# A change to a kernel

A Trainium2 kernel in raw Bass. Each change is traced through the code before it is run; then its result is given, and at the end why.

## The inputs

From the reference program:

~~~python
D_MODEL = 1024
BATCH = 1
SEQ = 128
DEPTH = 1
DEC_BATCH = 1
DEC_SEQ = 256
PAST_LEN = 128
GRID_W = 64
D_MIX = D_MODEL
D_RNN = D_MIX // 2
D_FOURIER = D_MIX - D_RNN
RNN_HEADS = 8
RNN_HEAD_DIM = D_RNN // RNN_HEADS
CONV_W = 4
CONV_LEFT = 2
RG_C = 8.0
FOURIER_GROUPS = 4
FOURIER_GROUP_DIM = D_FOURIER // FOURIER_GROUPS
D_IN = 2 * D_RNN + D_FOURIER
N_GROUPS = 4
EXPERTS_PER_GROUP = 4
N_EXPERTS = N_GROUPS * EXPERTS_PER_GROUP
TOP_K = 2
D_EXPERT = D_MODEL // 2
ALPHA = (2.0 * DEPTH) ** 0.25
BETA = (8.0 * DEPTH) ** -0.25
LN_EPS = 1e-5
N_MOD = 6
kernel_name = "hybrid_rglru_fnet_hmoe_flow_step"
~~~

The reference program's inputs, by name, type and shape:

~~~text
x_prompt: float32 [1, 128, 1024]
x_sample: float32 [1, 256, 1024]
state_rglru: float32 [1, 1, 2, 512]
c: float32 [1, 1024]
c_ctx: float32 [1024]
ln_in_g: float32 [1024]
ln_in_b: float32 [1024]
w_ada: float32 [1, 1024, 6144]
b_ada: float32 [1, 6144]
w_in: float32 [1, 1024, 1536]
conv_w: float32 [1, 4, 512]
conv_b: float32 [1, 512]
rg_wa: float32 [1, 2, 8, 64, 64]
rg_ba: float32 [1, 2, 512]
rg_wi: float32 [1, 2, 8, 64, 64]
rg_bi: float32 [1, 2, 512]
rg_lam: float32 [1, 2, 512]
fn_w: float32 [1, 4, 128, 128]
fn_b: float32 [1, 512]
w_out: float32 [1, 1024, 1024]
ln1_g: float32 [1, 1024]
ln1_b: float32 [1, 1024]
router_g_w: float32 [1, 1024, 4]
router_g_b: float32 [1, 4]
router_e_w: float32 [1, 1024, 16]
router_e_b: float32 [1, 16]
ex_w_gate: float32 [1, 16, 1024, 512]
ex_w_up: float32 [1, 16, 1024, 512]
ex_w_down: float32 [1, 16, 512, 1024]
ln2_g: float32 [1, 1024]
ln2_b: float32 [1, 1024]
~~~

## The kernel

This version passes the check below. Parts that the changes do not touch are left out, as marked.

~~~python
from contextlib import ExitStack
import numpy as np
import concourse.bass as bass
from concourse import mybir
F32 = mybir.dt.float32
F32R = mybir.dt.float32r
BF16 = mybir.dt.bfloat16
I32 = mybir.dt.int32
ALU = mybir.AluOpType
ACT = mybir.ActivationFunctionType
AX = mybir.AxisListType
P = 128
D = 1024
# ... lines 14 to 17 left out
NT = TOK // P
# ... lines 19 to 21 left out
NE = 16
# ... lines 23 to 27 left out
ALPHA = 2.0 ** 0.25
# ... lines 29 to 39 left out
CAP = P
PASSES = TOK // CAP
NSLOT = 2 * TOK
HS = NSLOT // 2
XCOL = NSLOT + CAP
NU = 3 * NE
LAST = NE - 1
# ... lines 47 to 59 left out
B_BA, B_BI, B_LAM, B_ST, B_FB, NB = 0, 8, 16, 24, 32, 36
SH1, SC1, G1, SH2, SC2, G2 = range(6)
def constants():
# ... lines 63 to 68 left out
    for pb in range(PASSES):
        c[:, C_ROW + 1 + pb] = np.arange(P) + pb * CAP
# ... lines 71 to 92 left out
def build(nc, t):
    ctx = ExitStack()
    with ctx:
# ... lines 96 to 103 left out
        xn = at("xn", o, [P, NT, D])
# ... lines 105 to 123 left out
        stat = keep("stat", [P, NT, 16])
# ... lines 125 to 149 left out
        assert end <= base + nc.sbuf_bytes_remaining
# ... lines 151 to 155 left out
        assert 12288 + KD // 2 * XCOL * 4 <= 26624 and KD // 2 * XCOL * 4 <= 16384
        xs = [at("xs0", A0 + 26624, [P, KD, CAP]), at("xs1", A0 + 30720, [P, KD, CAP])]
        sg = at("sg", A0 + 34816, [P, FE])
        hid = at("hid", A0 + 36864, [P, FE])
        hTs = at("hTs", A0 + 38912, [P, KF, CAP])
        selT = [at("selT0", A0 + 40960, [P, TOK], F32R), at("selT1", A0 + 70016, [P, TOK], F32R)]
        y12 = at("y12", A0 + 43008, [P, NT, D])
# ... lines 163 to 168 left out
        g2r = at("g2r", rows0 + 4 * D * 4, [P, 2, D])
        ln2 = at("ln2", rows0 + 6 * D * 4, [P, 2, D])
        hT = at("hT", B0, [P, KD, W])
        mixT = at("mixT", B0 + 6272, [P, CR, TOK])
        FTs = at("FTs", B0 + KD * W * 4, [P, 2, TOK])
        rtmp = at("rtmp", B0 + KD * W * 4, [P, 2, W])
        assert KD * W * 4 + 2 * W * 4 <= RB and 6272 + CR * TOK * 4 <= KD * W * 4 and B0 + RB == rows0
        o = B0 + RB
        gr = at("gr", o, [P, CR, W]); o += CR * W * 4
        xf = at("xf", o, [P, FG, W]); o += FG * W * 4
        Z = at("Z", o, [P, 2, NT, 2 * P]); o += 2 * NT * 2 * P * 4
        dft = at("dft", o, [P, NDFT]); o += NDFT * 4
        fnw = at("fnw", o, [P, FG, P]); o += FG * P * 4
        hfb = at("hfb", o, [P, 2, W]); o += 2 * W * 4
        assert o <= end
        rows = at("rows", rows0, [P, 8, D])
        o = A0
        gtmp = at("gtmp", o, [P, 3, 4, W])
        pos = at("pos", o, [P, 2, D])
        o += max(3 * 4 * W * 4, 2 * D * 4)
        xc = at("xc", o, [P, CR, W]); o += CR * W * 4
        xpad = at("xpad", o, [P, CR, XW + 1]); o += CR * (XW + 1) * 4
        lnin = at("lnin", o, [P, 2, D])
        wbd = at("wbd", o, [P, 16, P]); o += 16 * P * 4
        assert o <= B0, (o, B0)
        yfs = at("yfs", A0, [P, CR, TOK])
        rowA = at("rowA", B0 + 2 * RB, [P, P])
        rowB = at("rowB", B0 + 2 * RB + P * 4, [P, P])
        PS = ctx.enter_context(nc.psum_tensor("PS", [P, 8, 512], F32))
        s = {n: sem(n) for n in (
            "const_in iota_in rowA_in rowB_in lnin_in wbd_in smallw_in ln1_in ln2_in rtr_in cols_ps "
            "cols_sb cond_done zeroed ln_xhat xT_ps xT_sb mrow_sb modT_ps mod_sb h_done win_ps win_sb "
            "conv_done gate_ps gate_act rec_v mult_done q_done ta_done sq_done scan_done gelu_t gelu_th "
            "gelu_done yr_done z_ps z_sb f_ps f_sb yf_ps yf_sb row_ps row_sb mix_ps x1n "
            "x1_done h2_done mod2_done h2hi h2lo h2T_ps h2T_sb lg_ps assign_done rank_ps route_done "
            "pos_pool p1_used state_done st_ps st_row st_out tri_done dve_step act_step pool_step "
            "pw_done selA_done sel_done prow_ps prow_sb disp_ps disp_sb tail0 io_done comb_done "
# ... lines 206 to 212 stand in the diff
        ring_in = [sem(f"ring_in{k}") for k in range(SLOTS)]
        def unit3(buf, n=512):
            return buf[:, :].rearrange("p (k n) -> p k n", n=n)
        def need(eng, name, value):
            if isinstance(value, int) and value <= 0:
                return
            eng.wait_ge(s[name], value)
        def p1_loaded(eng, u):
            slot = (u + 1) % RING
            eng.wait_ge(ring_in[slot], 16 * ((u + 1) // RING + (slot > 0)))
        block = ctx.enter_context(nc.Block())
        ada = t["w_ada"][0].rearrange("(k p) n -> p k n", p=P)
        win = t["w_in"][0].rearrange("(k p) n -> p k n", p=P)
        wout = t["w_out"][0].rearrange("(k p) n -> p k n", p=P)
        p1_units = ([(ada, SH1 * D), (ada, SC1 * D), (win, 0), (ada, SH1 * D + 512), (ada, SC1 * D + 512)]
                    + [(win, 1024), (win, 512)]
                    + [(ada, G1 * D), (ada, G1 * D + 512), (ada, SH2 * D), (ada, SH2 * D + 512),
                       (ada, SC2 * D), (ada, SC2 * D + 512)]
                    + [(wout, 0), (wout, 512)] + [(ada, G2 * D), (ada, G2 * D + 512)])
        WIN_UNIT = [2, 5, 6]
        used_before = {RING: 1, RING + 1: 2, RING + 2: 5, RING + 3: 5}
        GATE_WITHIN = {5: 1, 6: 3, 7: 4, 8: 6}
        GATE_AFTER = {4: 0, 5: 2, 7: 5, 8: 7}
        ADA = [(SH1, 0), (SC1, 0), (SH1, 1), (SC1, 1), (G1, 0), (G1, 1), (SH2, 0), (SH2, 1), (SC2, 0), (SC2, 1),
               (G2, 0), (G2, 1)]
        ADA_GROUPS = [2, 4, 6, 10, 12]
        ADA_UNIT = [0, 1, 3, 4, 7, 8, 9, 10, 11, 12, 15, 16]
        ADA_COUNT = [1, 2, 3, 4, 8, 9, 10, 11, 12, 13, 16, 17]
        ABANK = [6, 6, 4, 6] + [6, 4] * 3 + [6, 6]
        experts = [
            t["ex_w_gate"][0].rearrange("e (k p) n -> p e k n", p=P),
            t["ex_w_up"][0].rearrange("e (k p) n -> p e k n", p=P),
            t["ex_w_down"][0].rearrange("e (k p) n -> p e k n", p=P),
        ]
        ring_base = [sum(1 for u in range(NP1) if (u + 1) % RING == k) if k < RING else 0 for k in range(SLOTS)]
        def unit(e, j):
            if j < 2:
                return j if e == 0 else 3 * e - 1 + j
            return min(3 * e + 4, NU - 1)
        order = sorted((unit(e, j), e, j) for e in range(NE) for j in range(3))
        def loaded(eng, v):
            eng.wait_ge(ring_in[v % SLOTS], 16 * (ring_base[v % SLOTS] + v // SLOTS + 1))
        def weights(v, n=512):
            return unit3(ring[v % SLOTS], n)
        def used(eng, v):
            need(eng, "unit_used", v + 1)
        def tokens_of(eng, e):
            return eng.value_load(cnt[0:1, 1 + e:2 + e], min_val=0, max_val=TOK)
        def fork(eng, n, few, many):
            with eng.If(n > HALF):
                many()
            with eng.Else():
                few()
        def most_of(eng):
            return eng.value_load(cnt[0:1, 0:1], min_val=0, max_val=TOK)
        def overflow(eng, most, body):
            with eng.If(most > CAP):
                with eng.Fori(1, PASSES) as pb:
                    with eng.If(most > pb * CAP):
                        with eng.Fori(0, NE) as e:
# ... lines 273 to 279 stand in the diff
        def y_parts(e):
            return (yh2, yl2) if e == LAST else (yh, yl)
        @block.sync
        def _(sp):
            for i in range(NT):
                tokens = t["x_prompt"][0] if i == 0 else t["x_sample"][0, (i - 1) * P:i * P]
                sp.dma_start(xn[:, i, :], tokens).then_inc(x_in[i], 16)
                if i > 0:
                    sp.dma_start(pos[:, i - 1, :], t["pos"][(i - 1) * P:i * P]).then_inc(pos_in[i - 1], 16)
            for u, (src, c0) in enumerate(p1_units):
                if u >= RING:
                    sp.wait_ge(s["p1_used"], used_before.get(u, u + 1 - RING))
                sp.dma_start(unit3(ring[(u + 1) % RING]), src[:, :, c0:c0 + 512]).then_inc(ring_in[(u + 1) % RING], 16)
                if u == 6:
                    sp.wait_ge(s["zeroed"], 1)
                    for gi, n in enumerate(("rg_wa", "rg_wi")):
                        for h in range(2):
                            sp.dma_start(wbd[64 * h:64 * h + 64, 8 * gi:8 * gi + 8, 64 * h:64 * h + 64],
                                         t[n][0].rearrange("d (c q) i j -> q i (d c) j", q=2)[h]).then_inc(s["wbd_in"], 16)
                    sp.dma_start(fnw[:, :, :], t["fn_w"][0].rearrange("g i j -> i g j")).then_inc(s["smallw_in"], 16)
                    sp.dma_start(dft[:, :], t["dft"]).then_inc(s["smallw_in"], 16)
                if u == 12:
                    sp.dma_start(cst[:, C_IOTA:], t["const"][:, C_IOTA:]).then_inc(s["iota_in"], 16)
            for v, e, j in order:
                if v < RING:
                    sp.wait_ge(s["p1_used"], NP1 + 1 - RING + v)
                elif v < SLOTS:
                    sp.wait_ge(s["x1_done"], NT)
                else:
                    sp.wait_ge(s["unit_used"], v - SLOTS + 1)
                sp.dma_start(weights(v, D if j == 2 else 512), experts[j][:, e]).then_inc(ring_in[v % SLOTS], 16)
            sp.wait_ge(s["unit_used"], NU - SLOTS + 1)
            for r, n in enumerate(("ln2_g", "ln2_b")):
                sp.dma_start(ln2[:, r, :], t[n].partition_broadcast(P)).then_inc(s["ln2_in"], 16)
            sp.wait_ge(s["route_done"], 1)
            most = most_of(sp)
            def again(k, pb, e):
                sp.wait_ge(s["ov_acc"], k * NT + 1)
                for j in range(3):
                    sp.dma_start(unit3(ring[j], D if j == 2 else 512),
# ... lines 320 to 326 stand in the diff
        @block.scalar
        def _(act):
            n_step = [0]
            def root(n):
                i = n % NT
                act.wait_ge(s["var_done"], n + 1)
                act.activation(stat[:, i, 13:14], stat[:, i, 13:14], ACT.Sqrt).then_inc(s["root_done"], 1)
            def link(ins):
                n_step[0] += 1
                ins.then_inc(s["act_step"], 1)
                act.wait_ge(s["act_step"], n_step[0])
            act.dma_start(rowA[0:NA, :], t["colsA"]).then_inc(s["rowA_in"], 16)
            act.dma_start(cst[:, 0:C_IOTA], t["const"][:, 0:C_IOTA]).then_inc(s["const_in"], 16)
            act.dma_start(rowB[0:NB, :], t["colsB"]).then_inc(s["rowB_in"], 16)
            act.wait_ge(s["cols_sb"], 1)
            for q, c0 in enumerate((A_CTX, A_C)):
                act.activation(cond[:, :, q], cols[:, c0:c0 + KD], ACT.Exp, scale=-1.0).then_inc(s["cond_done"], 1)
            act.activation(spl[:, 0, :], cols[:, NA + B_LAM:NA + B_LAM + 8], ACT.Abs).then_inc(s["act_step"], 1)
            n_step[0] += 1
            act.wait_ge(s["act_step"], n_step[0])
            act.activation(spl[:, 1, :], spl[:, 0, :], ACT.Exp, scale=-1.0).then_inc(s["cond_done"], 1)
            def ada_rows(n):
                act.wait_ge(s["p1_used"], ADA_COUNT[n])
                need(act, "modT_ps", n)
                act.copy(mrow[:, :], PS[:, ABANK[n], :]).then_inc(s["mrow_sb"], 1)
            def x_cols(i):
                if i == 0:
                    act.wait_ge(s["zeroed"], 3)
                for hf in range(2):
                    act.wait_ge(s["xT_ps"], 2 * i + hf + 1)
                    act.copy(hT[:, 4 * hf:4 * hf + 4, TC[i]:TC[i] + P],
                             PS[:, 2 * i + hf, :].rearrange("p (k n) -> p k n", n=P)).then_inc(s["xT_sb"], 1)
            root(0)
            x_cols(0)
            root(1)
            x_cols(1)
# ... lines 363 to 393 left out
            for w in range(12):
# ... lines 395 to 404 left out
                elif w < 8:
# ... lines 406 to 470 left out
            def x_in(e):
# ... lines 472 to 483 left out
                def many():
                    act.copy(dst[:, 0:KD // 2, :], xTa[:, :, bass.ds(off, CAP)])
                    act.copy(dst[:, KD // 2:, :], xTb[:, :, bass.ds(off, CAP)]).then_inc(s["xs_ready"], 1)
# ... lines 487 to 503 left out
            def y_out(e):
                used(act, unit(e, 2))
                if e < LAST:
# ... lines 507 to 517 left out
            def g2_copy(n):
                if n == 0:
                    used(act, unit(NE - 2, 0))
                act.wait_ge(s["g2_ps"], n + 1)
                act.copy(g2r[:, n // 2, (n % 2) * 512:(n % 2 + 1) * 512], PS[:, 7, :]).then_inc(s["g2_sb"], 1)
# ... lines 523 to 537 left out
            most = most_of(act)
            def again(k, pb, e):
                off = act.value_load(cnt[0:1, bass.ds(pb * NE + e + 1 + NE, 1)], min_val=0, max_val=NSLOT)
                act.wait_ge(s["ov_acc"], k * NT + 1)
                act.copy(xs[0][:, 0:KD // 2, :], xTa[:, :, bass.ds(off, CAP)])
                act.copy(xs[0][:, KD // 2:, :], xTb[:, :, bass.ds(off, CAP)]).then_inc(s["ov_xs"], 1)
# ... lines 544 to 549 left out
            overflow(act, most, again)
# ... lines 551 to 553 left out
        def _(dve):
            n_step = [0]
            n_norm = [0]
            def step(ins):
                n_step[0] += 1
                ins.then_inc(s["dve_step"], 1)
            def link(ins):
                step(ins)
                dve.wait_ge(s["dve_step"], n_step[0])
            def norm_var(x, st):
                step(dve.bn_stats(st[:, 0:6], x[:, 0:512]))
                link(dve.bn_stats(st[:, 6:12], x[:, 512:1024]))
                link(dve.bn_aggr(st[:, 12:14], st[:, 0:12].rearrange("p (a b) -> p a b", b=6)))
                dve.tensor_scalar(st[:, 13:14], st[:, 13:14], LN_EPS, None, ALU.add).then_inc(s["var_done"], 1)
            def norm_root(st):
                n_norm[0] += 1
                dve.wait_ge(s["root_done"], n_norm[0])
                link(dve.reciprocal(st[:, 13:14], st[:, 13:14]))
            def norm_stats(x, st):
                norm_var(x, st)
                norm_root(st)
# ... lines 575 to 585 left out
            for i in range(NT):
                dve.wait_ge(x_in[i], 16)
                if i > 0:
                    dve.wait_ge(pos_in[i - 1], 16)
                    link(dve.tensor_tensor(xn[:, i, :], xn[:, i, :], pos[:, i - 1, :], ALU.add))
                norm_stats(xn[:, i, :], stat[:, i, :])
                dve.tensor_scalar(xn[:, i, :], xn[:, i, :], stat[:, i, 12:13], stat[:, i, 13:14],
                                  ALU.subtract, ALU.mult).then_inc(s["ln_xhat"], 1)
# ... lines 594 to 615 left out
            def modulate(hf):
# ... lines 617 to 629 left out
                for k in range(k0, k0 + 4):
                    for q, (c0, n) in enumerate(SEG):
                        last = dve.tensor_scalar(hT[:, k, c0:c0 + n], hT[:, k, c0:c0 + n], cmod[:, 0, k, q:q + 1],
                                                 cmod[:, 1, k, q:q + 1], ALU.mult, ALU.add)
                    last.then_inc(s["h_done"], 1)
# ... lines 635 to 638 left out
            for c in range(CR):
                dve.wait_ge(s["win_sb"], c + 1)
                for k in range(4):
# ... lines 642 to 645 left out
                    elif k < 3:
# ... lines 647 to 651 left out
            for b in range(2):
# ... lines 653 to 662 left out
                for it in range(4 * b, 4 * b + 4):
                    c, d = it // 2, it % 2
                    for n, (c0, m) in enumerate(SEG):
                        st = cols[:, NA + B_ST + 4 * d + c:NA + B_ST + 4 * d + c + 1] if n else 0.0
# ... lines 667 to 669 left out
                        sc_ = dve.tensor_tensor_scan(h_, a_, b_, st, ALU.mult, ALU.add)
# ... lines 671 to 674 left out
                    dve.wait_ge(s["dve_step"], n_step[0])
# ... lines 676 to 691 left out
            for c in range(CR):
# ... lines 693 to 696 left out
                dve.wait_ge(s["dve_step"], n_step[0])
                dve.nop().then_inc(s["yr_done"], 1)
# ... lines 699 to 710 left out
            for i in range(NT):
                link(dve.tensor_tensor(xn[:, i, :], xn[:, i, :], lnin[:, 0, :], ALU.mult))
                step(dve.tensor_tensor(xn[:, i, :], xn[:, i, :], lnin[:, 1, :], ALU.add))
            dve.wait_ge(s["row_sb"], 2)
            dve.wait_ge(s["dve_step"], n_step[0])
            def low_part(i):
                dve.wait_ge(s["h2hi"], i + 1)
                dve.wait_ge(s["h2_done"], i + 1)
                dve.tensor_tensor(h2L[:, i, :], tts[i], h2H[:, i, :].bitcast(F32), ALU.subtract).then_inc(s["h2lo"], 1)
            for i in range(NT):
# ... lines 721 to 724 left out
                x, m = xn[:, i, :], tts[i]
                link(dve.tensor_tensor(m, PS[:, 2 * i:2 * i + 2, :].rearrange("p a n -> p (a n)"),
                                       rows[:, 1 if i else 0, :], ALU.mult))
                link(dve.scalar_tensor_tensor(out=x, in0=x, scalar=ALPHA, in1=m, op0=ALU.mult, op1=ALU.add))
                norm_var(x, stat[:, i, :])
# ... lines 730 to 732 left out
                step(dve.scalar_tensor_tensor(out=m, in0=x, scalar=stat[:, i, 12:13], in1=rows[:, 2 + q, :],
                                              op0=ALU.subtract, op1=ALU.mult))
                norm_root(stat[:, i, :])
                dve.scalar_tensor_tensor(out=m, in0=m, scalar=stat[:, i, 13:14], in1=rows[:, 4 + q, :],
                                         op0=ALU.mult, op1=ALU.add).then_inc(s["h2_done"], 1)
                dve.tensor_scalar(x, x, stat[:, i, 12:13], stat[:, i, 13:14], ALU.subtract, ALU.mult)\
# ... lines 739 to 761 left out
            link(dve.tensor_tensor(rt[:, 5, :, 0:NG], gl, wide(rs[:, 0, :], NG), ALU.subtract))
# ... lines 763 to 773 left out
            dve.tensor_tensor(rs[:, 4, :], rs[:, 2, :], rs[:, 1, :], ALU.subtract).then_inc(s["assign_done"], 1)
            link(dve.tensor_tensor_scan(rt[:, 3].rearrange("p i e -> p (i e)"), cst[:, C_SEG:C_SEG + NT * NE],
                                        rt[:, 4].rearrange("p i e -> p (i e)"), 0.0, ALU.mult, ALU.add))
            dve.tensor_tensor(before16[:, :, :], rt[:, 3], rt[:, 4], ALU.subtract).then_inc(s["assign_done"], 1)
# ... lines 778 to 783 left out
            dve.wait_ge(s["dve_step"], n_step[0] - 1)
            step(dve.tensor_reduce(pw[:, 0, :], rt[:, 3], AX.X, ALU.add))
            step(dve.tensor_reduce(pw[:, 1, :], rt[:, 4], AX.X, ALU.add))
            dve.wait_ge(s["dve_step"], n_step[0])
            dve.nop().then_inc(s["pw_done"], 1)
# ... lines 789 to 812 left out
            for pb in range(PASSES):
                step(dve.tensor_scalar(cnt[:, 1 + NE + pb * NE:1 + NE + (pb + 1) * NE], off, float(pb * CAP),
                                       float(NSLOT), ALU.add, ALU.min))
            dve.wait_ge(s["dve_step"], n_step[0])
            dve.nop().then_inc(s["route_done"], 1)
# ... lines 818 to 861 left out
                    dve.tensor_scalar(seltmp[:, :], Prow[:, 0, :], io[:, q, e:e + 1], None, ALU.is_equal)\
                        .then_inc(s["selA2"], 1)
                    dve.wait_ge(s["selA2"], e + 1)
                    dve.scalar_tensor_tensor(out=selT[e % 2][:, :], in0=Prow[:, 1, :], scalar=io[:, q, e:e + 1],
                                             in1=seltmp[:, :], op0=ALU.is_equal, op1=ALU.add).then_inc(s["selT_done"], 1)
                fork(dve, counts[e], lambda: rows_of(0), lambda: rows_of(1))
            def y_low(e):
                dve.wait_ge(s["yh_done"], e + 1)
                high, low = y_parts(e)
                fork(dve, counts[e],
                     lambda: dve.tensor_tensor(low[:, 0:512], PS[:, 3, :], high[:, 0:512].bitcast(F32), ALU.subtract)
                     .then_inc(s["yl_done"], 1),
                     lambda: dve.tensor_tensor(low[:, :], PS[:, 3:5, :].rearrange("p a n -> p (a n)"),
                                               high[:, :].bitcast(F32), ALU.subtract).then_inc(s["yl_done"], 1))
            def gather(e, i):
                dve.wait_ge(s["c_ps"], NT * e + i + 1)
                b = c_banks(e, i)
                src = PS[:, b:b + 2, :].rearrange("p a n -> p (a n)")
                if e == 0:
                    dve.tensor_scalar(y12[:, i, :], src, comb[:, i, e:e + 1], None, ALU.mult).then_inc(s["acc_done"], 1)
                else:
                    dve.wait_ge(s["acc_done"], NT * (e - 1) + i + 1)
                    dve.scalar_tensor_tensor(out=y12[:, i, :], in0=src, scalar=comb[:, i, e:e + 1], in1=y12[:, i, :],
                                             op0=ALU.mult, op1=ALU.add).then_inc(s["acc_done"], 1)
            def settle(i):
                m = y12[:, i, :]
                if i == 0:
                    dve.wait_ge(s["g2_sb"], 4)
                dve.wait_ge(s["acc_done"], NT * (LAST - 1) + i + 1)
                link(dve.tensor_tensor(m, m, g2r[:, 1 if i else 0, :], ALU.mult))
                step(dve.scalar_tensor_tensor(out=m, in0=xn[:, i, :], scalar=ALPHA, in1=m, op0=ALU.mult, op1=ALU.add))
            def gather_z(e, i):
                b = c_banks(e, i)
                dve.wait_ge(s["c_ps"], NT * e + i + 1)
                dve.wait_ge(s["dve_step"], n_step[0])
                dve.scalar_tensor_tensor(out=gsum[:, :], in0=PS[:, b:b + 2, :].rearrange("p a n -> p (a n)"),
# ... lines 898 to 903 stand in the diff
            for e in range(LAST):
                silu(e + 1)
                if e:
                    gather(e - 1, 0)
                hidden(e + 1)
                choose(e)
                if e:
                    gather(e - 1, 1)
                if e == LAST - 1:
                    choose(LAST)
                y_low(e)
# ... lines 915 to 931 stand in the diff
                                         op0=ALU.add, op1=ALU.mult).then_inc(s["ov_silu"], 1)
                dve.wait_ge(s["ov_silu"], k + 1)
                dve.wait_ge(s["ov_u"], k + 1)
                dve.scalar_tensor_tensor(out=hid[:, :], in0=sg[:, :], scalar=0.5, in1=PS[:, 1, :],
                                         op0=ALU.mult, op1=ALU.mult).then_inc(s["ov_hid"], 1)
                row = io[:, bass.ds(pb + 1, 1), bass.ds(e, 1)].rearrange("p a b -> p (a b)")
                dve.tensor_scalar(seltmp[:, :], Prow[:, 0, :], row, None, ALU.is_equal).then_inc(s["ov_selA"], 1)
                dve.wait_ge(s["ov_selA"], k + 1)
                dve.scalar_tensor_tensor(out=selT[0][:, :], in0=Prow[:, 1, :], scalar=row,
                                         in1=seltmp[:, :], op0=ALU.is_equal, op1=ALU.add).then_inc(s["ov_sel"], 1)
                dve.wait_ge(s["ov_yh"], k + 1)
                dve.tensor_tensor(yl[:, :], PS[:, 3:5, :].rearrange("p a n -> p (a n)"),
                                  yh[:, :].bitcast(F32), ALU.subtract).then_inc(s["ov_yl"], 1)
                for i in range(NT):
                    dve.wait_ge(s["ov_c"], k * NT + i + 1)
                    dve.wait_ge(s["ov_acc"], k * NT + i + 1)
                    dve.scalar_tensor_tensor(out=gsum[:, :], in0=PS[:, 5:7, :].rearrange("p a n -> p (a n)"),
                                             scalar=comb[:, i, bass.ds(e, 1)], in1=g2r[:, 1 if i else 0, :],
# ... lines 950 to 971 stand in the diff
            def link(ins):
                n_step[0] += 1
                ins.then_inc(s["pool_step"], 1)
                pool.wait_ge(s["pool_step"], n_step[0])
            pool.memset(wbd[:, :, :], 0.0).then_inc(s["zeroed"], 1)
            pool.memset(cond32[:, :, :], 0.0).then_inc(s["zeroed"], 1)
            pool.memset(xpad[:, :, 0:2], 0.0)
            pool.memset(xpad[:, :, 2 + W:XW], 0.0)
            pool.memset(hT[:, :, SEQ:SEQ + 3], 0.0)
            pool.memset(hT[:, :, W - 1:W], 0.0).then_inc(s["zeroed"], 1)
            def q_item(it):
                pool.wait_ge(s["gate_act"], it + 1)
                g = gtmp[:, 1, it % 4]
                link(pool.tensor_scalar(g, g, 1.0, None, ALU.add))
                pool.tensor_tensor(g, g, xc[:, it // 2, :], ALU.mult).then_inc(s["q_done"], 1)
            pool.wait_ge(s["conv_done"], CR)
            for it in range(8):
                q_item(it)
            for c in range(CR):
                tg, g = xpad[:, c, 0:W], gr[:, c, :]
                pool.wait_ge(s["win_sb"], 8 + c + 1)
                link(pool.tensor_tensor(tg, g, g, ALU.mult))
                link(pool.tensor_scalar(tg, tg, 0.044715, 1.0, ALU.mult, ALU.add))
                pool.tensor_tensor(tg, tg, g, ALU.mult).then_inc(s["gelu_t"], 1)
                pool.wait_ge(s["gelu_th"], c + 1)
                link(pool.tensor_scalar(tg, tg, 1.0, None, ALU.add))
                pool.tensor_tensor(g, g, tg, ALU.mult).then_inc(s["gelu_done"], 1)
            pool.dma_start(wr[:, :, 0:NG], t["router_g_w"][0].rearrange("(k p) n -> p k n", p=P)).then_inc(s["rtr_in"], 16)
            pool.dma_start(wr[:, :, NG:], t["router_e_w"][0].rearrange("(k p) n -> p k n", p=P)).then_inc(s["rtr_in"], 16)
            pool.dma_start(rb[:, 0:NG], t["router_g_b"].partition_broadcast(P)).then_inc(s["rtr_in"], 16)
            pool.dma_start(rb[:, NG:], t["router_e_b"].partition_broadcast(P)).then_inc(s["rtr_in"], 16)
            pool.wait_ge(s["ln1_in"], 32)
            for i in range(NT):
                pool.wait_ge(s["x1n"], i + 1)
                link(pool.tensor_tensor(xn[:, i, :], xn[:, i, :], rows[:, 6, :], ALU.mult))
                pool.tensor_tensor(xn[:, i, :], xn[:, i, :], rows[:, 7, :], ALU.add).then_inc(s["x1_done"], 1)
            pool.wait_ge(s["st_row"], 1)
            pool.dma_start(t["new_state"], strow[0:2 * CR, :]).then_inc(s["st_out"], 16)
            pool.wait_ge(s["st_out"], 16)
            pool.wait_ge(s["lg_ps"], 1)
# ... lines 1012 to 1017 stand in the diff
            pe.wait_ge(s["const_in"], 16)
            pe.wait_ge(s["rowA_in"], 16)
            pe.transpose(PS[:, 0, 0:NA], rowA[0:NA, :], cst[0:NA, C_ID:C_ID + NA])
            pe.wait_ge(s["rowB_in"], 16)
            pe.transpose(PS[:, 0, NA:NA + NB], rowB[0:NB, :], cst[0:NB, C_ID:C_ID + NB]).then_inc(s["cols_ps"], 1)
            def ada_sums(n, u):
                p1_loaded(pe, u)
                w = unit3(ring[(u + 1) % RING])
                if n == 2:
                    pe.wait_ge(s["xT_sb"], 6)
                elif n == 5:
                    pe.wait_ge(s["mrow_sb"], 4)
                elif n:
                    pe.wait_ge(s["mrow_sb"], {1: 1, 3: 2, 4: 4}.get(n, n - 1 if n < 10 else n))
                for k in range(KD):
                    j = k % 4
                    mm = pe.matmul(PS[32 * j:32 * j + 32, ABANK[n], :], cond32[:, k, :], w[:, k, :],
                                   start=(k < 4), stop=(k >= 4))
                mm.then_inc(s["p1_used"], 1)
            def ada_cols(n):
                c0 = ADA[n][0] * KD + 4 * ADA[n][1]
                if n in ADA_GROUPS:
                    pe.wait_ge(s["mod_sb"], n)
                pe.wait_ge(s["mrow_sb"], n + 1)
                for q in range(4):
                    mm = pe.matmul(PS[:, 7, 2 * (c0 + q):2 * (c0 + q) + 2], mrow[:, q * P:(q + 1) * P],
                                   cst[:, C_SUM:C_SUM + 2], start=True, stop=True)
                mm.then_inc(s["modT_ps"], 1)
            pe.wait_ge(s["cond_done"], 6)
            def x_cols(i):
                pe.wait_ge(s["ln_xhat"], i + 1)
                if i == 0:
                    pe.wait_ge(s["cols_sb"], 1)
                for k in range(KD):
                    mm = pe.transpose(PS[:, 2 * i + k // 4, (k % 4) * P:(k % 4 + 1) * P], xn[:, i, k * P:(k + 1) * P], ident)
                    if k % 4 == 3:
# ... lines 1054 to 1165 left out
            for i in range(NT):
                for h in range(2):
                    if i == 0:
                        p1_loaded(pe, 13 + h)
                    for n, c in enumerate((4, 5, 6, 7, 0, 1, 2, 3)):
# ... lines 1171 to 1177 left out
                        elif n == KD - 1 and h == 1:
# ... lines 1179 to 1270 left out
                if e == 0:
                    pe.wait_ge(s["prow_sb"], 1)
                def tiles(n):
                    for c in range(n):
                        mm = pe.transpose(PS[:, 2, c * P:(c + 1) * P], hid[:, c * P:(c + 1) * P], ident)
                    mm.then_inc(s["ht_ps"], 1)
                fork(pe, counts[e], lambda: tiles(2), lambda: tiles(4))
            def project_out(e):
                v = unit(e, 2)
                pe.wait_ge(s["hts_done"], e + 1)
                need(pe, "yh_done", e)
                need(pe, "yl_done", e)
                loaded(pe, v)
                w = weights(v, D)
                def few():
                    for f in range(KF):
                        x = hTs[:, f % 2, HALF * (f // 2):HALF * (f // 2 + 1)]
                        for h in range(2):
                            mm = pe.matmul(PS[HALF * h:HALF * (h + 1), 3, :], x, w[:, f, h * 512:(h + 1) * 512],
                                           start=(f == 0), stop=(f == KF - 1))
                    mm.then_inc(s["unit_used"], 1)
                def many():
                    for f in range(KF):
                        for h in range(2):
                            mm = pe.matmul(PS[:, 3 + h, :], hTs[:, f, :], w[:, f, h * 512:(h + 1) * 512],
                                           start=(f == 0), stop=(f == KF - 1))
                    mm.then_inc(s["unit_used"], 1)
                fork(pe, counts[e], few, many)
            def combine(e, i):
                if i == 0:
                    pe.wait_ge(s["yh_done"], e + 1)
                    pe.wait_ge(s["yl_done"], e + 1)
                    pe.wait_ge(s["selT_done"], e + 1)
                if e < LAST - 1:
                    need(pe, "acc_done", NT * e + i)
                elif e == LAST - 1:
                    if i == 0:
# ... lines 1308 to 1315 stand in the diff
                def few():
                    for q, part in enumerate(parts):
                        for h in range(2):
                            mm = pe.matmul(PS[:, b + h, :], m[HALF * h:HALF * (h + 1), i * P:(i + 1) * P],
                                           part[HALF * h:HALF * (h + 1), 0:512], start=(q == 0), stop=(q == 1))
                    mm.then_inc(s["c_ps"], 1)
                def many():
                    for q, part in enumerate(parts):
                        for h in range(2):
                            mm = pe.matmul(PS[:, b + h, :], m[:, i * P:(i + 1) * P], part[:, h * 512:(h + 1) * 512],
                                           start=(q == 0), stop=(q == 1))
                    mm.then_inc(s["c_ps"], 1)
                fork(pe, counts[e], few, many)
            def g2_row(n):
                need(pe, "g2_sb", n)
                for k in range(KF):
                    mm = pe.matmul(PS[:, 7, k * P:(k + 1) * P],
                                   modT[:, G2 * KD + 4 * (n % 2) + k, n // 2:n // 2 + 1].broadcast_to([P, P]), ident,
                                   start=True, stop=True)
                mm.then_inc(s["g2_ps"], 1)
            pe.wait_ge(s["route_done"], 1)
            project_in(0, 0)
            project_in(0, 1)
            for e in range(LAST):
                project_in(e + 1, 0)
                if e:
                    combine(e - 1, 0)
                if e == G2_AT:
                    g2_row(0)
                turn(e)
                if e == G2_AT:
                    g2_row(1)
                project_in(e + 1, 1)
                if e:
                    combine(e - 1, 1)
                if e == G2_AT:
                    g2_row(2)
                project_out(e)
                if e:
                    combine(e - 1, 2)
                if e == G2_AT:
                    g2_row(3)
# ... lines 1358 to 1365 stand in the diff
            def again(k, pb, e):
                pe.wait_ge(s["ov_xs"], k + 1)
                pe.wait_ge(s["ov_in"], k * 48 + 48)
                for j in range(2):
                    w = unit3(ring[j])
                    for c in range(KD):
                        mm = pe.matmul(PS[:, j, :], xs[0][:, c, :], w[:, c, :], start=(c == 0), stop=(c == KD - 1))
                    mm.then_inc(s["ov_u" if j else "ov_g"], 1)
                pe.wait_ge(s["ov_hid"], k + 1)
                for c in range(KF):
                    mm = pe.transpose(PS[:, 2, c * P:(c + 1) * P], hid[:, c * P:(c + 1) * P], ident)
                mm.then_inc(s["ov_ht"], 1)
                pe.wait_ge(s["ov_hts"], k + 1)
                w = unit3(ring[2], D)
                for f in range(KF):
                    for h in range(2):
                        mm = pe.matmul(PS[:, 3 + h, :], hTs[:, f, :], w[:, f, h * 512:(h + 1) * 512],
                                       start=(f == 0), stop=(f == KF - 1))
                mm.then_inc(s["ov_y"], 1)
                pe.wait_ge(s["ov_sel"], k + 1)
                pe.wait_ge(s["ov_yl"], k + 1)
                for i in range(NT):
                    pe.wait_ge(s["ov_acc"], k * NT + i + 1)
                    for part in (yh, yl):
                        for h in range(2):
                            mm = pe.matmul(PS[:, 5 + h, :], selT[0][:, i * P:(i + 1) * P],
                                           part[:, h * 512:(h + 1) * 512], start=(part is yh), stop=(part is yl))
                    mm.then_inc(s["ov_c"], 1)
            overflow(pe, most, again)
_INS = ["x_prompt", "x_sample", "w_ada", "w_in", "rg_wa", "rg_wi", "fn_w", "w_out", "router_g_w", "router_e_w",
        "router_g_b", "router_e_b", "ex_w_gate", "ex_w_up", "ex_w_down", "ln1_g", "ln1_b", "ln2_g", "ln2_b"]
_COLS_A = ["c", "c_ctx", "b_ada", "ln_in_g", "ln_in_b", "conv_w", "conv_b", "ln1_g", "ln1_b"]
_COLS_B = ["rg_ba", "rg_bi", "rg_lam", "state_rglru", "fn_b"]
def kernel(**inputs):
    import concourse.bacc as _bacc
    from concourse.bass_utils import run_bass_kernel_spmd as _run
# ... lines 1402 to 1420 left out
~~~

## The check

Each version is built for the chip and then run in the instruction-level simulator with its race detector on. The run must end, and the outputs must be finite and agree with the reference within bounds. A version can fail by a data race, a semaphore race, a deadlock, NaN or inf, wrong values, a read of memory that it has not written, or a refusal by the build. The simulator fills memory that was never written with NaN and refuses most reads of bytes that still belong to an earlier tile. The race detector takes semaphore waits and drains, with what follows from them, as order. Queue order serves between TensorE's matmuls and transposes, except in the row-tile case below; on another engine it does not order a compute instruction's write after an earlier compute instruction's read, whatever the distance. It also counts as data races, when nothing orders them, two engines on one PSUM bank and 32-partition quadrant, reads included; two matmuls from different row tiles of one tiling mode into one bank and quadrant; and two Pool instructions in which different Q7 cores both read or both write the same 16 partitions, the cores being counted from each operand's start partition. A wait on an engine's compute instruction covers its earlier compute instructions. Most reads of SBUF or PSUM bytes last written under another tensor's name are refused, padding included.

## Change 1, to the kernel above

~~~diff
--- before.py
+++ after.py
@@ -206,7 +206,7 @@
             "unit_used xs_ready sg_done silu_done hid_done ht_ps hts_done yh_done yl_done selA2 selT_done "
             "c_ps acc_done main_done ov_in ov_xs ov_g ov_u ov_sg ov_silu ov_hid ov_ht ov_hts ov_y ov_yh "
             "ov_yl ov_selA ov_sel ov_c ov_part ov_acc "
-            "g2_ps g2_sb fin_done "
+            "g2_ps g2_sb fin_done fin_last settled norm0_ready "
             "out_done var_done root_done").split()}
         pos_in = [sem(f"pos_in{i}") for i in range(NT - 1)]
         x_in = [sem(f"x_in{i}") for i in range(NT)]
@@ -273,7 +273,7 @@
                             body(pb * NE + e - NE, pb, e)
         def c_banks(e, i):
             if e == LAST:
-                return (5, 0, 3)[i]
+                return (5, 3, 0)[i]
             if e == LAST - 1:
                 return (0, 5, 0)[i]
             return 5
@@ -320,7 +320,10 @@
                                  experts[j][:, bass.ds(e, 1)].rearrange("p a k n -> p (a k) n")).then_inc(s["ov_in"], 16)
             overflow(sp, most, again)
             for i in range(NT):
-                sp.wait_ge(s["fin_done"], i + 1)
+                if i < NT - 1:
+                    sp.wait_ge(s["fin_done"], i + 1)
+                else:
+                    sp.wait_ge(s["fin_last"], 1)
                 dst = t["y_prompt"][0] if i == 0 else t["y_sample"][0, (i - 1) * P:i * P]
                 sp.dma_start(dst, y12[:, i, :]).then_inc(s["out_done"], 16)
             sp.wait_ge(s["out_done"], 16 * NT)
@@ -898,6 +901,8 @@
                                          scalar=comb[:, i, e:e + 1], in1=g2r[:, 1 if i else 0, :],
                                          op0=ALU.mult, op1=ALU.mult).then_inc(s["acc_done"], 1)
                 dve.wait_ge(s["acc_done"], NT * e + i + 1)
+                if i == NT - 1:
+                    dve.wait_ge(s["settled"], 1)
                 step(dve.tensor_tensor(y12[:, i, :], y12[:, i, :], gsum[:, :], ALU.add))
             silu(0)
             hidden(0)
@@ -915,17 +920,12 @@
                 if e:
                     gather(e - 1, 2)
             gather(LAST - 1, 0)
+            gather(LAST - 1, 1)
             settle(0)
+            settle(1)
             y_low(LAST)
-            gather(LAST - 1, 1)
             gather(LAST - 1, 2)
-            settle(1)
-            settle(2)
             most = most_of(dve)
-            for i in range(NT):
-                gather_z(LAST, i)
-            dve.wait_ge(s["dve_step"], n_step[0])
-            dve.nop().then_inc(s["ov_acc"], 1)
             def again(k, pb, e):
                 dve.wait_ge(s["ov_sg"], k + 1)
                 dve.scalar_tensor_tensor(out=sg[:, :], in0=sg[:, :], scalar=1.0, in1=PS[:, 0, :],
@@ -950,22 +950,51 @@
                                              op0=ALU.mult, op1=ALU.mult).then_inc(s["ov_part"], 1)
                     dve.wait_ge(s["ov_part"], k * NT + i + 1)
                     dve.tensor_tensor(y12[:, i, :], y12[:, i, :], gsum[:, :], ALU.add).then_inc(s["ov_acc"], 1)
-            overflow(dve, most, again)
             def spread(i):
                 st, m = stat[:, i, :], y12[:, i, :]
-                if i == 0:
-                    dve.wait_ge(s["ln2_in"], 32)
                 step(dve.scalar_tensor_tensor(out=m, in0=m, scalar=st[:, 12:13], in1=ln2[:, 0, :],
                                               op0=ALU.subtract, op1=ALU.mult))
                 norm_root(st)
                 dve.scalar_tensor_tensor(out=m, in0=m, scalar=st[:, 13:14], in1=ln2[:, 1, :],
-                                         op0=ALU.mult, op1=ALU.add).then_inc(s["fin_done"], 1)
-            norm_var(y12[:, 0, :], stat[:, 0, :])
-            norm_var(y12[:, 1, :], stat[:, 1, :])
-            spread(0)
-            norm_var(y12[:, 2, :], stat[:, 2, :])
-            spread(1)
-            spread(2)
+                                         op0=ALU.mult, op1=ALU.add).then_inc(s["fin_last"], 1)
+            def xhat(i):
+                st, m = stat[:, i, :], y12[:, i, :]
+                norm_root(st)
+                dve.tensor_scalar(m, m, st[:, 12:13], st[:, 13:14], ALU.subtract, ALU.mult).then_inc(s["norm0_ready"], 1)
+            def end_var(i):
+                dve.wait_ge(s["dve_step"], n_step[0])
+                norm_var(y12[:, i, :], stat[:, i, :])
+            def plain():
+                gather_z(LAST, 0)
+                end_var(0)
+                gather_z(LAST, 1)
+                xhat(0)
+                end_var(1)
+                gather_z(LAST, 2)
+                xhat(1)
+                end_var(2)
+                spread(2)
+            def with_overflow():
+                for i in range(NT):
+                    gather_z(LAST, i)
+                dve.wait_ge(s["dve_step"], n_step[0])
+                dve.nop().then_inc(s["ov_acc"], 1)
+                overflow(dve, most, again)
+                for i in range(NT):
+                    end_var(i)
+                    if i < NT - 1:
+                        xhat(i)
+                    else:
+                        spread(i)
+            dve.wait_ge(s["ln2_in"], 32)
+            before = n_step[0], n_norm[0]
+            with dve.If(most < CAP + 1):
+                plain()
+            counted = n_step[0], n_norm[0]
+            n_step[0], n_norm[0] = before
+            with dve.Else():
+                with_overflow()
+            assert counted == (n_step[0], n_norm[0])
         @block.gpsimd
         def _(pool):
             n_step = [0]
@@ -1012,6 +1041,18 @@
             pool.wait_ge(s["h2lo"], NT)
             pool.memset(xTa[:, :, NSLOT:], 0.0)
             pool.memset(xTb[:, :, NSLOT:], 0.0).then_inc(s["tail0"], 1)
+            last = NT - 1
+            pool.wait_ge(s["x1_done"], NT)
+            link(pool.tensor_scalar(xn[:, last, :], xn[:, last, :], ALPHA, None, ALU.mult))
+            pool.wait_ge(s["g2_sb"], 4)
+            pool.wait_ge(s["acc_done"], NT * LAST)
+            link(pool.tensor_tensor(y12[:, last, :], y12[:, last, :], g2r[:, 1, :], ALU.mult))
+            pool.tensor_tensor(y12[:, last, :], y12[:, last, :], xn[:, last, :], ALU.add).then_inc(s["settled"], 1)
+            pool.wait_ge(s["ln2_in"], 32)
+            for i in range(NT - 1):
+                pool.wait_ge(s["norm0_ready"], i + 1)
+                link(pool.tensor_tensor(y12[:, i, :], y12[:, i, :], ln2[:, 0, :], ALU.mult))
+                pool.tensor_tensor(y12[:, i, :], y12[:, i, :], ln2[:, 1, :], ALU.add).then_inc(s["fin_done"], 1)
         @block.tensor
         def _(pe):
             ident = cst[:, C_ID:C_ID + P]
@@ -1308,8 +1349,10 @@
                         pe.wait_ge(s["hid_done"], NE)
                     else:
                         pe.wait_ge(s["acc_done"], NT * e + i - 1)
-                elif i < NT - 1:
-                    pe.wait_ge(s["acc_done"], NT * e + i - 1)
+                elif i == 0:
+                    pe.wait_ge(s["acc_done"], NT * e - 1)
+                elif i == NT - 1:
+                    pe.wait_ge(s["acc_done"], NT * e)
                 m = selT[e % 2]
                 b = c_banks(e, i)
                 parts = y_parts(e)
@@ -1358,8 +1401,8 @@
             turn(LAST)
             combine(LAST - 1, 0)
             most = most_of(pe)
+            combine(LAST - 1, 1)
             project_out(LAST)
-            combine(LAST - 1, 1)
             combine(LAST - 1, 2)
             for i in range(NT):
                 combine(LAST, i)
~~~

### Trace

1. Hunks in order.
 - Semaphores `fin_last`, `settled`, `norm0_ready` are added.
 - `c_banks(LAST, i)` goes from (5,0,3) to (5,3,0).
 - SP waits `fin_last` for row 2 and `fin_done` for rows 0 and 1.
 - `gather_z` waits `settled` at i == 2.
 - DVE runs `gather(14,1)` and `settle(1)` earlier. `settle(2)` and the flat `gather_z` loop are removed.
 - DVE's tail becomes an If/Else of `plain` and `with_overflow`, using `xhat`, `end_var` and a shorter `spread`.
 - Pool scales `xn[:,2]`, settles `y12[:,2]`, and applies ln2 to y12 rows 0 and 1.
 - `combine`'s LAST waits change, and PE issues `combine(14,1)` before `project_out(15)`.

2. PSUM banks on PE, with NT = 3 and LAST = 15. The issue order and banks are: combine(14,0) 0-1, combine(14,1) 5-6, project_out(15) 3-4, combine(14,2) 0-1, combine(15,0) 5-6, combine(15,1) 3-4, combine(15,2) 0-1. Does each overwrite wait for the reader?
 - combine(14,1) waits `acc_done` 42+1-1 = 42, so every gather of expert 13 has left 5-6.
 - combine(14,2) waits 43, so gather(14,0) has read 0-1.
 - combine(15,0) waits `NT * e - 1` = 44, so gather(14,1) has read 5-6.
 - combine(15,2) waits `NT * e` = 45, so gather(14,2) has read 0-1.

 All four agree with the new bank table.

3. combine(15,1) has no `acc_done` wait. Can it hit banks 3-4 while ACT or DVE still reads y of expert 15? combine(15,0), earlier on the same queue, waits `yh_done` 16 and `yl_done` 16. `y_low` puts `yl_done` on the subtraction that reads bank 3 (or 3:5). Part of ACT's `y_out` is left out, but DVE waits `yh_done` before `y_low` reads the same bank. The guard therefore covers both readers as printed.

4. Row tiles. In the `few` form, h=0 uses partitions 0:64 into bank b, and h=1 uses 64:128 into b+1. Could two row tiles meet in one bank? Banks 5, 3 and 0 always take the lower tile, and 6, 4 and 1 the upper. project_out's `few` takes all 128 rows and splits columns, and combine(15,1) follows it through `yl_done`. No pair is left unordered.

5. Cycle check around the move. DVE's gather(14,1) needs `c_ps` 44, which combine(14,1) gives before project_out(15). `y_low(15)` needs `yh_done` 16, hence project_out(15), whose waits are `hts_done` 16, `yh_done` 15 and `yl_done` 15, all from earlier work. gather(14,2) needs `c_ps` 45 from combine(14,2), which needs only `acc_done` 43. combine(15,2) needs 45, and DVE reaches that before any `gather_z`. The chain goes one way. `settle(0)` also waits `g2_sb` 4; the g2 rows are issued by PE inside its expert loop at `G2_AT`.

6. Settling row 2 on Pool. The steps are `xn*ALPHA` in place, then `y12*g2r`, then the add.
 - `xn[:,2]`: Pool's own add wrote it and Pool waits `x1_done` 3. DVE's last printed accesses to that row precede `x1n`. `settle` now touches only rows 0 and 1. No later printed reader of row 2 exists.
 - `y12[:,2]`: Pool waits `acc_done` 45, which is gather(14,2), its last accumulation.
 - `g2r`: Pool waits `g2_sb` 4, ACT's four copies.
 - Back on DVE, gather_z(15,2) waits `settled` 1 before `y12[:, i, :] += gsum`.

 The value matches the old settle(2): g2·y plus ALPHA·xn. Both multiplies go through `link`, so each dependent Pool instruction waits its producer. All operands are SBUF and start at partition 0, so the Q7 core split agrees. The Trainium skill's GPSIMD page bars PSUM, and none is touched.

7. `plain`, run by hand. gather_z(0) waits `c_ps` 46 and `dve_step`, writes gsum (`acc_done` 46), waits it, and adds. end_var(0) waits the add, then runs bn_stats twice, bn_aggr and the epsilon add; the links order these. gather_z(1) writes gsum only after a `dve_step` wait covering the previous add's read. `xhat(0)` waits `root_done`, links the reciprocal, then rewrites y12 row 0. Row 0's bn_stats reads were covered by the links of `norm_var`. end_var(1) waits the add of row 1. gather_z(2), xhat(1), end_var(2) and spread(2) repeat this with row 2. In `spread`, the first write to row 2 follows the links after its bn_stats reads, and the reciprocal's link orders it before the final `fin_last` instruction. The Trainium skill's VectorE page warns that DRAIN does not protect a same-engine read after write; every such pair here has a semaphore.

8. Does ACT's root order match? Variances appear in the order 0, 1, 2 in both branches, and roots are waited in that order through `n_norm`. ACT's tail after `overflow(act, most, again)` is left out, so its calls are unseen; the removed code also produced 0, 1, 2.

9. `with_overflow`. The nop bringing `ov_acc` to 1 exists only here. Are other engines left waiting in `plain`? SP's printed `ov_acc` wait and ACT's sit inside `eng.If(most > CAP)`, and `most < CAP + 1` is its integer complement. All load the same `cnt[0:1, 0:1]`. After the loop, end_var(0) waits only `dve_step`, which the overflow body never increments. Is y12 still being written? Rows 0 and 1 were added before the final `ov_part` wait, which covers earlier DVE instructions. Row 2's add is uncovered then, but end_var(0) touches row 0, and its links cover that add long before end_var(2).

10. Step counts. `plain`: 3 adds + 9 norm steps + 2 reciprocals in xhat + 2 in spread = 16. `with_overflow`: 3 + 9 + 2 + 2 = 16. Norms are 3 in each. The assert holds, and `before` resets the counts for the second branch. Between If and Else stands only Python arithmetic, and `plain` has no nested If to steal the Else.

11. Final rows. Pool waits `norm0_ready` i+1 and `ln2_in` 32, multiplies with a link, then adds with `fin_done`. SP waits `fin_done` 1, then 2, then `fin_last` 1. DVE waits `ln2_in` 32 before `spread` too. Each new semaphore has one incrementing engine in order, so no wait can be met by a different increment. xhat·g + b equals the old formula up to rounding. ln2 is written under its own name by SP.

12. Weighing. No fault is found on banks, order, counts or values. The riskiest new access is Pool's in-place update of `y12[:,2]` between two DVE writers, closed by `acc_done` NT*LAST before it and `dve.wait_ge(s["settled"], 1)` after it. The second is combine(15,1) into banks 3-4, closed by `yl_done` 16. The residual doubt lies in the hidden ACT tail and in nesting Fori inside Else. The forecast is a pass.

Verdict before the run: it passes the check (chance of passing: 86 in 100).

### Result

The version passed the check. It also gave the right result on a Trainium2 chip.

## Why change 1 passed

A near version failed with a semaphore race:

~~~text
SemaphoreRace: DVE (I-3166) increments semaphore 210:fin_done from 2 to 3 and is not ordered after SP (I-325)'s wait for it >= 1, which can be met by Pool (I-3429) (incremented it to 1) and also by this update: on hardware the wait may pass after either.
~~~

From that version to this one:

~~~diff
--- before.py
+++ after.py
@@ -207,5 +207,5 @@
             "c_ps acc_done main_done ov_in ov_xs ov_g ov_u ov_sg ov_silu ov_hid ov_ht ov_hts ov_y ov_yh "
             "ov_yl ov_selA ov_sel ov_c ov_part ov_acc "
-            "g2_ps g2_sb fin_done settled norm0_ready "
+            "g2_ps g2_sb fin_done fin_last settled norm0_ready "
             "out_done var_done root_done").split()}
         pos_in = [sem(f"pos_in{i}") for i in range(NT - 1)]
@@ -321,5 +321,8 @@
             overflow(sp, most, again)
             for i in range(NT):
-                sp.wait_ge(s["fin_done"], i + 1)
+                if i < NT - 1:
+                    sp.wait_ge(s["fin_done"], i + 1)
+                else:
+                    sp.wait_ge(s["fin_last"], 1)
                 dst = t["y_prompt"][0] if i == 0 else t["y_sample"][0, (i - 1) * P:i * P]
                 sp.dma_start(dst, y12[:, i, :]).then_inc(s["out_done"], 16)
@@ -954,5 +957,5 @@
                 norm_root(st)
                 dve.scalar_tensor_tensor(out=m, in0=m, scalar=st[:, 13:14], in1=ln2[:, 1, :],
-                                         op0=ALU.mult, op1=ALU.add).then_inc(s["fin_done"], 1)
+                                         op0=ALU.mult, op1=ALU.add).then_inc(s["fin_last"], 1)
             def xhat(i):
                 st, m = stat[:, i, :], y12[:, i, :]
~~~

The easiest break was the final handshake with SP. Rows 0 and 1 are now finished by Pool, `pool.tensor_tensor(y12[:, i, :], y12[:, i, :], ln2[:, 1, :], ALU.add).then_inc(s["fin_done"], 1)`, while row 2 is finished by DVE in `spread`. DVE never waits for Pool's two results.

The near version had both engines raise `fin_done`. The message names the pair: SP's wait for `>= 1` can be met by Pool's increment and also by DVE's update. Were DVE's increment first, SP could send row 0 while Pool was still applying `ln2` to it.

This version moves DVE's increment to `.then_inc(s["fin_last"], 1)`, and SP waits `sp.wait_ge(s["fin_last"], 1)` for row 2. `fin_done` then comes from Pool alone, in row order, so values 1 and 2 can mean only rows 0 and 1.

The deciding rule comes from the message: a wait that one engine's increment can meet must not also be open to another engine's increment that is ordered neither after that wait nor after the increments it counts. In the starting kernel DVE made all three `fin_done` increments, in row order, and that protected the same counting wait.

The other handover holds too: `acc_done` at `NT * LAST` precedes Pool's update of row 2, and `settled` precedes DVE's add.

The trace in hindsight. The forecast was right. Step 11 decided it: "Each new semaphore has one incrementing engine in order", with Pool alone on `fin_done` and SP taking row 2 from `fin_last`. Step 12 ranked other accesses as riskier than this handshake.

The recounts hold: `acc_done` 42, 43, 44 and 45 in step 2, and 16 counted DVE steps per branch in step 10. Step 5's list of the waits of project_out(15) leaves out `loaded(pe, v)`, which the move does not change.

Step 8 left ACT's final root calls unseen, and step 3 part of `y_out`. The result settles that the build accepts a `Fori` inside the `Else` and that the roots are supplied on the path taken. Whether the check's inputs ever enter `with_overflow` is not shown.

To carry over. When part of a counted series of completions moves to a second engine, check every wait on that semaphore for increments by both engines that nothing orders; a count then no longer says which row is finished.
